# A change to a kernel

A Trainium2 kernel in Tile. Each change is traced through the code before it is run; then its result is given, and at the end why.

## The inputs

From the reference program:

~~~python
D_MODEL = 1024
BATCH = 1
SEQ = 4096
DEPTH = 1
DEC_BATCH = 1
DEC_SEQ = 32
PAST_LEN = 1024
CHUNK = 64
D_MIX = 2 * D_MODEL
SSD_WIDTH = D_MODEL
SSD_HEAD_DIM = 64
SSD_HEADS = SSD_WIDTH // SSD_HEAD_DIM
SSD_GROUPS = 2
SSD_STATE = 128
SSD_CONV_W = 4
SSD_CHUNK = CHUNK
CONV_DIM = SSD_WIDTH + 2 * SSD_GROUPS * SSD_STATE
GMLP_WIDTH = D_MIX - SSD_WIDTH
GMLP_GROUPS = 8
GMLP_GROUP_DIM = GMLP_WIDTH // GMLP_GROUPS
GMLP_CHUNK = 128
D_IN_PROJ = SSD_WIDTH + CONV_DIM + SSD_HEADS + 3 * GMLP_WIDTH
EPS = 1e-6
kernel_name = "hybrid_ssd_gmlp_stream_step"
_drawn_inputs = setup_inputs
def setup_inputs(seed: int = 0) -> dict:
    key = jax.random.key(seed)
    ks = jax.random.split(key, 24)
    f32 = jnp.float32
    nrm = lambda k, s: jax.random.normal(k, s, dtype=f32)
    dt0 = jnp.exp(jax.random.uniform(ks[10], (DEPTH, SSD_HEADS), dtype=f32,
                                     minval=np.log(1e-3), maxval=np.log(1e-1)))
    return {
        "x_prompt": nrm(ks[0], (BATCH, SEQ, D_MODEL)),
        "x_sample": nrm(ks[1], (DEC_BATCH, DEC_SEQ, D_MODEL)),
        "state_conv": nrm(ks[2], (DEPTH, DEC_BATCH, SSD_CONV_W - 1, CONV_DIM)),
        "state_ssm": 0.1 * nrm(ks[3], (DEPTH, DEC_BATCH, SSD_HEADS, SSD_HEAD_DIM, SSD_STATE)),
        "c_prompt": nrm(ks[4], (BATCH, D_MODEL)),
        "c_sample": nrm(ks[5], (DEC_BATCH, D_MODEL)),
        "w_ada": 0.3 * D_MODEL ** -0.5 * nrm(ks[6], (DEPTH, D_MODEL, 3 * D_MODEL)),
        "b_ada": 0.01 * nrm(ks[7], (DEPTH, 3 * D_MODEL)),
        "g_pre": 1.0 + 0.1 * nrm(ks[8], (DEPTH, D_MODEL)),
        "g_post": 1.0 + 0.1 * nrm(ks[9], (DEPTH, D_MODEL)),
        "w_in": D_MODEL ** -0.5 * nrm(ks[11], (DEPTH, D_MODEL, D_IN_PROJ)),
        "conv_w": SSD_CONV_W ** -0.5 * nrm(ks[12], (DEPTH, SSD_CONV_W, CONV_DIM)),
        "conv_b": 0.01 * nrm(ks[13], (DEPTH, CONV_DIM)),
        "dt_bias": dt0 + jnp.log(-jnp.expm1(-dt0)),
        "a_log": jnp.log(jax.random.uniform(ks[14], (DEPTH, SSD_HEADS), dtype=f32, minval=1.0, maxval=16.0)),
        "d_skip": 1.0 + 0.1 * nrm(ks[15], (DEPTH, SSD_HEADS)),
        "g_v": 1.0 + 0.1 * nrm(ks[16], (DEPTH, GMLP_WIDTH)),
        "beta_v": 0.01 * nrm(ks[17], (DEPTH, GMLP_WIDTH)),
        "w_s": GMLP_CHUNK ** -0.5 * nrm(ks[18], (DEPTH, GMLP_GROUPS, GMLP_CHUNK, GMLP_CHUNK)),
        "b_s": 1.0 + 0.1 * nrm(ks[19], (DEPTH, GMLP_GROUPS, GMLP_CHUNK)),
        "w_out": D_MIX ** -0.5 * nrm(ks[20], (DEPTH, D_MIX, D_MODEL)),
    }
def setup_inputs(seed=0):
    import zlib
    import numpy as np
    out = dict(_drawn_inputs(seed))
    spreads = {}
    factors = {'g_post': 3.05, 'conv_b': 2.952, 'd_skip': 8.0, 'beta_v': 5.798, 'b_s': 4.925}
    for name, (base, spread) in spreads.items():
        noise = np.random.default_rng([zlib.crc32(name.encode()), seed]).standard_normal(out[name].shape)
        drawn = base * np.exp(spread * noise) if base else spread * noise
        out[name] = __import__('jax').numpy.asarray(drawn.astype(out[name].dtype))
    for name, factor in factors.items():
        out[name] = (out[name] * factor).astype(out[name].dtype)
    return out
~~~

## The kernel

This version passes the check below. Parts that the changes do not touch are left out, as marked.

~~~python
import itertools
import math
from contextlib import ExitStack
import concourse.bass as bass
import concourse.tile as tile
from concourse import mybir
from concourse._compat import with_exitstack
from concourse.masks import make_identity
F32 = mybir.dt.float32
F16 = mybir.dt.float16
BF16 = mybir.dt.bfloat16
I32 = mybir.dt.int32
# ... lines 13 to 15 left out
P = 128
DM = 1024
KT = DM // P
HD = 64
NH = 16
EPS = 1e-6
B23 = float(2 ** 23)
V_SC = 1024.0
RSQRT_MAGIC = float(0x5F3759DF)
OFF_Z, OFF_X, OFF_B, OFF_C, OFF_DT = 0, 1024, 2048, 2304, 2560
OFF_U, OFF_V, OFF_G = 2576, 3600, 4624
R_SH, R_SC, R_GP, R_CW, R_CB, R_BV, R_GV, R_D = 0, 8, 16, 24, 72, 84, 92, 100
# ... lines 28 to 33 stand in the diff
class Work:
    pass
class Stream:
    def __init__(self, name, idx, x, y, T, Q):
        self.name, self.idx, self.x, self.y, self.T, self.Q = name, idx, x, y, T, Q
        self.nch = T // Q
        self.end = False
@with_exitstack
def hybrid_step_kernel(ctx: ExitStack, tc: tile.TileContext, io: dict, out: list):
# ... lines 43 to 50 left out
    T = 512
    NB = SEQ // T
    SB = min(3, NB - 1)
    TS = x_s.shape[0]
    prompt = Stream("p", 0, x_p, y_p[0], T, P)
    sample = Stream("s", 1, x_s, y_s[0], TS, TS)
    const = ctx.enter_context(tc.tile_pool(name="const", bufs=1))
    wk = ctx.enter_context(tc.tile_pool(name="wk", bufs=1))
    psp = ctx.enter_context(tc.tile_pool(name="psp", bufs=8, space=bass.MemoryType.PSUM))
    dram = ctx.enter_context(tc.tile_pool(name="dram", bufs=1, space=bass.MemoryType.DRAM))
    def psum(name="ps"):
        return psp.tile([P, 512], F32, tag="ps", name=name)
    def big(name):
        return wk.tile([P, DM], F32, tag="big", name=name, bufs=6)
    def wslot(shape, dt, name):
        return wk.tile(shape, dt, tag="w", name=name, bufs=4)
    def region(b, name):
        return wk.tile([P, 7, 2, 4, 256], F16, tag=f"R{b % 2}", name=name, bufs=1)
    def tmp2(st, name):
        return wk.tile([P, st.T], F32, tag="t2" + st.name, name=name, bufs=5 if st is prompt else 2)
    def small(shape, name, dt=F32, bufs=2):
        return wk.tile(shape, dt, tag="sm_" + name, name=name, bufs=bufs)
    pend = []
    clk = [0, 0]
    def later(lag, fn, *args):
        if lag == 0:
            fn(*args)
            return
        clk[1] += 1
        pend.append((clk[0] + lag, clk[1], fn, args))
    def tick():
        clk[0] += 1
        while True:
            due = sorted((p for p in pend if p[0] <= clk[0]), key=lambda p: p[:2])
            if not due:
                return
            pend.remove(due[0])
            due[0][2](*due[0][3])
# ... lines 89 to 91 left out
    def newton(dst, t, yi, a):
        nc.vector.tensor_single_scalar(yi, t.bitcast(I32), 1, op=ALU.logical_shift_right)
        nc.vector.tensor_scalar(yi, yi, -1.0, RSQRT_MAGIC, op0=ALU.mult, op1=ALU.add)
        y = yi.bitcast(F32)
        for it in range(3):
            nc.vector.tensor_mul(a, y, y)
            nc.vector.tensor_mul(a, a, t)
            nc.vector.tensor_scalar(a, a, -0.5, 1.5, op0=ALU.mult, op1=ALU.add)
            nc.vector.tensor_mul(dst if it == 2 else y, y, a)
# ... lines 101 to 113 left out
    ps = psum("ps_rows")
# ... lines 115 to 128 left out
    def phase_a(st, t0, u, lag_sq, lag, then):
        cs = (u, u + 2) if st is prompt else (0,)
        ssq = small([P, len(cs)], "ssq" + st.name)
        xt = [load_x(st, t0 + c * st.Q, st.Q, "xa") for c in cs]
        later(lag_sq, phase_a_squares, st, xt, ssq)
        later(lag, phase_a_norm, st, xt, ssq, then)
        return xt
# ... lines 136 to 139 left out
    def phase_a_norm(st, xt, ssq, then):
        Q, n, nm = st.Q, len(xt), st.name
        t = small([P, n], "nt" + nm)[0:Q]
        nc.vector.tensor_scalar(t, ssq[0:Q], 1.0 / DM, EPS, op0=ALU.mult, op1=ALU.add)
        rs = small([P, n], "nr" + nm)[0:Q]
        yi = small([P, n], "ny" + nm, I32)[0:Q]
        a = small([P, n], "na" + nm)[0:Q]
        newton(rs, t, yi, a)
        for c, x in enumerate(xt):
# ... lines 149 to 152 left out
        then(xt)
    def new_rows(st, b):
        if st is prompt:
            st.hN = region(b, "hTp")
# ... lines 157 to 163 stand in the diff
        for k in range(2):
            for c in range(n):
                i = k * n + c
                nc.tensor.transpose(ps[:, i * Q:(i + 1) * Q], xt[c][0:Q, (q + 4 * k) * P:(q + 4 * k + 1) * P],
                                    ident[0:Q, 0:Q])
        return ps
    def phase_a_split(st, ps, u, q, alt=False):
        hN, n = st.hN, 2 * P if st is prompt else st.T
        t = tmp2(prompt, "ta")
        for k in range(2):
            g, s = [x[:, st.idx, q + 4 * k:q + 4 * k + 1] for x in (gcol, scol)]
            if alt:
                nc.vector.tensor_scalar(t[:, k * n:(k + 1) * n], ps[:, k * n:(k + 1) * n], g, s, op0=ALU.mult, op1=ALU.add)
            else:
                nc.scalar.activation(t[:, k * n:(k + 1) * n], ps[:, k * n:(k + 1) * n], AF.Identity, scale=g, bias=s)
        tt = nc.vector.tensor_tensor
        if st is sample:
            tt(t[:, 2 * n:3 * n], t[:, n:2 * n], t[:, 0:n], op=ALU.subtract)
            parts = [(t[:, 0:3 * n].rearrange("p (i t) -> p i t", i=3), slice(0, 3), slice(0, n))]
        else:
            d = tmp2(prompt, "tb")
            b11, b12, b21, b22 = [t[:, i * P:(i + 1) * P] for i in range(4)]
            t2, t3, n4 = [d[:, i * P:(i + 1) * P] for i in range(3)]
            tt(t3, b22, b12, op=ALU.subtract)
            tt(t2, t3, b11, op=ALU.add)
            tt(b12, b12, b11, op=ALU.subtract)
            tt(n4, b21, t2, op=ALU.subtract)
            cs = slice(u * P, (u + 1) * P)
            parts = [(t.rearrange("p (i t) -> p i t", i=4), slice(0, 4), cs),
                     (d[:, 0:3 * P].rearrange("p (i t) -> p i t", i=3), slice(4, 7), cs)]
        for i, (src, slots, cs) in enumerate(parts):
            split(hN[:, slots, 0, q, cs], hN[:, slots, 1, q, cs], src, nc.vector if alt and i else nc.gpsimd)
    def split(hi, lo, src, eng):
        nc.scalar.activation(hi, src, AF.Copy)
        eng.tensor_tensor(lo, src, hi, op=ALU.subtract)
# ... lines 199 to 213 left out
        ps = psum("ps_ssq")
# ... lines 215 to 257 left out
    def wtile(k, s, first):
# ... lines 259 to 265 left out
        for pi in range(2):
            w0, w1 = w.f[2 * pi:2 * pi + 2]
            src = operand(s, w0[:, 0:512], w0[:, 512:1024], w1[:, 0:512], w1[:, 512:1024],
# ... lines 269 to 307 left out
    def v_tile(s, h, first):
# ... lines 309 to 320 left out
        if s == 1 and not vtmp:
            vtmp.extend(wk.tile([P, 512], F32, tag=tag, name="vtmp", bufs=n) for tag, n in (("xdtp", 1), ("xsTp", 3), ("xsTp", 3), ("xsTp", 3)))
        for qq in range(2):
            q = 2 * h + qq
            src = operand(s, vw[0][q], vw[0][q + 4], vw[1][q], vw[1][q + 4],
# ... lines 326 to 329 left out
    def o_tile(half, k2, first):
        def parts(wt):
            wf = wslot([P, 2, 512], F32, "wf")
            nc.sync.dma_start(out=wf, in_=w_out_v[:, 2 * k2:2 * k2 + 2, half * 512:half * 512 + 512])
            return [(wt[:, :, 0], wt[:, :, 1], wf)]
        return mtile(o_dram, half * 8 + k2, parts, oscale.s, first)
    order, ready = [], []
    G0 = 4
    def plan():
        def out(first, n):
            for k in range(n):
                if first and 0 <= k - G0 < KT:
                    order.append((load_wa, (2, k - G0)))
                order.append((o_tile, (k // 8, k % 8, first)))
        for b in range(NB):
            first = b == 0
# ... lines 346 to 352 stand in the diff
        while order and len(ready) < n:
            fn, args = order.pop(0)
            ready.append(fn(*args))
# ... lines 356 to 358 left out
    def mod_rows(part, kts, pg, wget):
        for kt in kts:
            wa = wget(kt)
            for half in range(2):
                nc.tensor.matmul(pg[half][0:2], sc_c[:, kt, :], wa[half],
                                 start=(kt == 0), stop=(kt == KT - 1))
    def load_wa(part, kt):
        wa = wslot([P, DM], F32, "wa")
        nc.sync.dma_start(out=wa, in_=w_ada[kt * P:(kt + 1) * P, part * DM:(part + 1) * DM])
# ... lines 368 to 370 left out
        for half in range(2):
# ... lines 372 to 412 left out
        ps = psum("ps_rows")
# ... lines 414 to 426 left out
        for half in range(2):
# ... lines 428 to 436 left out
    for half in range(2):
        vw.append([wk.tile([P, 512], F32, tag="mixp", name="vw", bufs=16) for _ in range(KT)])
# ... lines 439 to 445 left out
    ps = psum("ps_modT")
    for part in range(2):
        for ct in range(KT):
            c0 = part * 2 * KT + ct * 2
            nc.tensor.transpose(ps[:, c0:c0 + 2], mrow[part][0:2, ct * P:(ct + 1) * P], ident[0:2, 0:2])
    for part, dst, row in ((0, scol, R_SH), (1, gcol, R_SC)):
# ... lines 452 to 458 left out
    nc.vector.tensor_scalar(bnd, gcol, math.sqrt(DM), None, op0=ALU.mult)
    nc.vector.tensor_single_scalar(bnd.bitcast(I32), bnd.bitcast(I32), 0x7FFFFFFF, op=ALU.bitwise_and)
    nc.vector.tensor_single_scalar(bnd2.bitcast(I32), scol.bitcast(I32), 0x7FFFFFFF, op=ALU.bitwise_and)
# ... lines 462 to 464 left out
    ps = psum("ps_bmx")
# ... lines 466 to 469 left out
    ps = psum("ps_bm1")
# ... lines 471 to 486 left out
    sp = {}
    def sp_load(g):
        sp[g] = small([P, 2 * P], "sp")
        nc.sync.dma_start(out=sp[g], in_=sp_dram[:, g, :])
    def begin(st, kind, i):
        w, Ts = Work(), st.T
# ... lines 493 to 501 left out
        w.xp = ([wk.tile([P, Ts + 3], F32, tag="L" + st.name, name="xp", bufs=4) for _ in range(2)] if kind == "b" else
                [wk.tile([P, Ts + 3], F32, tag="xp" + st.name, name="xp", bufs=2)])
        w.ct = (8 + i, 10 + i) if kind == "b" else (i,)
        for xp, ct in zip(w.xp, w.ct):
            nc.scalar.activation(xp[:, 0:3], st.halo[:, :, ct], AF.Copy)
        w.d = [xp[:, 3:Ts + 3] for xp in w.xp]
        if kind == "p":
            w.d.append(wk.tile([P, Ts], F32, tag="zs" + st.name, name="zs", bufs=nzs))
# ... lines 510 to 534 left out
        if sample in active:
            ps_f = psum("ps_few")
            pv = ps_f[:, 0:8 * TS].rearrange("p (c a t) -> p c a t", c=4, a=2)
        for s, (name, starts, slot) in enumerate(STEPS):
# ... lines 539 to 562 left out
        if sample in active:
# ... lines 564 to 574 left out
    def conv(st, xp, ct, dst):
        Ts = st.T
# ... lines 577 to 594 left out
    def dt_stage(st):
        Q, n = st.Q, st.nch
        nm = st.name
        ps = psum("ps_dt")
# ... lines 599 to 607 left out
        tmp = tmp2(prompt, "dtt")[0:Q, 0:5 * n * NH].rearrange("q (i c h) -> q i c h", i=5, h=NH)
# ... lines 609 to 611 left out
        nc.vector.tensor_tensor(t, t, dtb[0:Q].unsqueeze(1).to_broadcast([Q, n, NH]), op=ALU.add)
# ... lines 613 to 621 left out
        nc.vector.scalar_tensor_tensor(p, p, 1.0, z, op0=ALU.add, op1=ALU.mult)
        nc.vector.tensor_scalar_max(t, t, 0.0)
# ... lines 624 to 630 stand in the diff
            return small([P, n, NH], name + nm, dt, bufs)[0:Q]
        ps = psum("ps_ac")
# ... lines 633 to 635 left out
        st.ac = t3("ac")
        nc.vector.tensor_copy(st.ac.rearrange("q c h -> q (c h)"), ps[0:Q, 0:n * NH])
        st.dc = small([P, n, NH], "dc" + nm, bufs=1)
        nc.scalar.activation(st.dc.rearrange("q c h -> q (c h)"), ps[:, 256:256 + n * NH], AF.Exp)
        st.de = t3("de")
        nc.vector.tensor_tensor(st.de, ps[0:Q, 256:256 + n * NH].rearrange("q (c h) -> q c h", h=NH),
                                st.ac, op=ALU.subtract)
        nc.scalar.activation(st.de, st.de, AF.Exp)
        later(5, dt_rows, st)
    def dt_rows(st):
        Q, n, nm = st.Q, st.nch, st.name
        ps = psum("ps_a3")
# ... lines 648 to 651 left out
        st.acd = dram.tile([NH, st.T], F32, tag="acd" + nm, name="acd" + nm, bufs=2)
# ... lines 653 to 659 left out
    def c_stage(st, g, w):
        cT = wk.tile([P, st.T], F32, tag="cT" + st.name, name="cT", bufs=2)
# ... lines 662 to 664 left out
    def bc_stage(st, g):
        Q, n, Ts, nm = st.Q, st.nch, st.T, st.name
        bT, cT = st.bT[g], st.cT[g]
        ps = psum("ps_bt")
        for c in range(n):
            nc.tensor.transpose(ps[0:Q, c * P:(c + 1) * P], bT[:, c * Q:(c + 1) * Q], ident)
        bt = wk.tile([P, n, P], F32, tag="bt" + nm, name="bt", bufs=2)
        nc.scalar.activation(bt[0:Q].rearrange("q c m -> q (c m)"), ps[0:Q, 0:n * P], AF.Copy)
        st.bt.append(bt)
        ps = psum("ps_cb")
        for c in range(n):
            sl = slice(c * Q, (c + 1) * Q)
            nc.tensor.matmul(ps[0:Q, sl], bT[:, sl], cT[:, sl], start=True, stop=True)
        cb = wk.tile([P, n, Q], F32, tag="cb" + nm, name="cb", bufs=2)
        nc.vector.tensor_tensor(cb[0:Q], ps[0:Q, 0:Ts].rearrange("q (c l) -> q c l", l=Q),
                                tri[0:Q, 0:Q].unsqueeze(1).to_broadcast([Q, n, Q]), op=ALU.mult)
        st.cb.append(cb)
    NCH = T // P
    def by_rows(ps, x, w, first, last):
        steps = [(kk, a, b) for kk in range(2) for a, b in ((0, 0), (0, 1), (1, 0))]
# ... lines 685 to 687 left out
            seq = [(c, 3 * kk + n) for kk in range(2) for ns in ((0, 1), (2,)) for c in range(NCH) for n in ns]
        for i, (c, n) in enumerate(seq):
# ... lines 690 to 695 stand in the diff
            cs = slice(ct * P, (ct + 1) * P)
            nc.tensor.matmul(pv[:, :, ct], w[:, 0, cs], x, start=(first and ct == 0), stop=False)
            nc.tensor.matmul(pv[:, 0, ct], w[:, 1, cs], x[:, 0, :], start=False, stop=(last and ct == 3))
    def by_token(ps, hi, lo):
        t = tmp2(prompt, "byt")[:, 0:4 * TS]
        nc.scalar.activation(t, lo, AF.Copy)
# ... lines 702 to 715 stand in the diff
                    acc[i, name] = psum("ps_v")
                ps, n = acc[i, name], 0
                for q in range(4):
                    for a, b in PARTS:
                        nc.tensor.matmul(ps, prompt.h[:, slot, a, q, i * P:(i + 1) * P], wt[q // 2][:, q % 2, b, :],
# ... lines 721 to 723 left out
                tick()
                tick()
            if sample in active and s in FEW:
                j, op = FEW[s]
                for q in range(4):
# ... lines 729 to 735 stand in the diff
            for j in range(2):
                ps = psum("ps_v")
                by_token(ps, ps_t[:, 4 * j * TS:4 * (j + 1) * TS], ps_t[:, (8 + 4 * j) * TS:(12 + 4 * j) * TS])
# ... lines 739 to 779 stand in the diff
        last = len(st.mix) == 15
        if not st.mix:
            st.acc = wk.tile([P, st.T], F32, tag="acc" + st.name, name="acc", bufs=1)
            nc.scalar.activation(st.acc, m, AF.Square)
        else:
            sq = tmp2(st, "sq")
            nc.scalar.activation(sq, m, AF.Square)
            if last:
                st.accb = tmp2(st, "accb").bitcast(BF16)[:, 0:st.T]
            eng = nc.vector if last and st.end else nc.gpsimd
            eng.tensor_tensor(st.accb if last else st.acc, st.acc, sq, op=ALU.add)
        st.mix[k] = m
# ... lines 792 to 813 stand in the diff
            L = w.L[hh] = w.L[hh][0:Q]
            for c in range(st.nch):
                nc.scalar.activation(L[:, c, :], L[:, c, :], AF.Relu, scale=-1.0, bias=st.ac[:, c, 2 * j + hh:2 * j + hh + 1])
        later(1, pair_exp, st, j, w)
    def pair_exp(st, j, w):
# ... lines 819 to 872 stand in the diff
                nc.tensor.matmul(ps_y[hh * HD:(hh + 1) * HD, c * Q:(c + 1) * Q],
# ... lines 874 to 887 stand in the diff
        if st is sample:
            mx = st.mx[g]
            nc.gpsimd.tensor_tensor(mx, m, mx, op=ALU.mult)
            later(3, add_mix, st, 8 + g, mx)
# ... lines 892 to 897 stand in the diff
        Q, n, Ts = st.Q, st.nch, st.T
        ps = psum("ps_sp")
        d0 = g % 4 * P
        wsT = sp[g][:, 0:P].bitcast(F16).rearrange("p (a t) -> p a t", a=2)
        for c in range(n):
# ... lines 903 to 908 stand in the diff
                                       sp[g][:, P:P + Q].unsqueeze(1).to_broadcast([P, n, Q]),
                                       op0=ALU.mult, op1=ALU.add)
    def sample_spatial(g):
        sp_load(g)
        sample.mx.append(new_mix(sample))
        spatial(sample, g, sample.mx[g])
    def finalize_mix(st):
        Ts, nm, Q, n = st.T, st.name, st.Q, st.nch
        ps = psum("ps_ms")
        nc.tensor.matmul(ps[:, 0:Ts], onesb, st.accb, start=True, stop=True)
        sb = tmp2(st, "sb")
        nc.vector.tensor_scalar_max(sb, ps[:, 0:Ts], 2.0 ** -60)
        sbi = sb.bitcast(I32)
# ... lines 922 to 924 left out
        st.msplit = []
        for i in range(16):
            later(i // 2 * 4, mix_split, st, i, st.mix[i], sb)
    def mix_split(st, i, m, sb):
# ... lines 929 to 937 stand in the diff
        st.c2 = small([P, n], "c2" + nm)[0:Q]
        t = tmp2(st, "cd")[0:Q].rearrange("q (c t) -> q c t", c=n)
        nc.vector.tensor_tensor(t, sb[0:Q].rearrange("q (c t) -> q c t", c=n),
                                ident[0:Q, 0:Q].unsqueeze(1).to_broadcast([Q, n, Q]), op=ALU.mult)
        nc.vector.tensor_reduce(st.c2, t, axis=AX.X, op=ALU.add)
        nc.vector.tensor_scalar(st.c2, st.c2, oscale.s[0:Q], None, op0=ALU.mult)
        nc.vector.tensor_mul(st.c2, st.c2, st.c2)
        nc.vector.tensor_scalar(st.c2, st.c2, EPS, None, op0=ALU.mult)
    def out_rows_last(st, c, ps):
        Q = st.Q
        t, r, a = [small([P, 1], nm)[0:Q] for nm in ("ntp", "nrp", "nap")]
        yi = small([P, 1], "nyp", I32)[0:Q]
        nc.vector.tensor_tensor(t, st.os[0:Q, c, 0:1], st.os[0:Q, c, 1:2], op=ALU.add)
        nc.vector.scalar_tensor_tensor(t, t, 1.0 / DM, st.c2[:, c:c + 1], op0=ALU.mult, op1=ALU.add)
        newton(r, t, yi, a)
# ... lines 953 to 968 stand in the diff
            w = region(i, "wl").rearrange("p i a k t -> p (i a k t)")[:, 0:8192]
            w = w.rearrange("p (j k a c) -> p j k a c", j=4, k=2, a=2)
            for k in range(4):
                nc.sync.dma_start(out=w[:, k].rearrange("p a k c -> p (a k c)"), in_=o_dram[8 + 4 * i + k])
                wt.append(w[:, k])
        st.gp = gate_row(st)
        yield
        for c in range(st.nch):
            ps = psum("ps_out")
            for k2 in range(8):
                for kk in range(2):
                    for i, (a, b) in enumerate(((0, 0), (0, 1), (1, 0))):
# ... lines 981 to 985 left out
    def out_proj(active, first, final=False):
        for st in active:
            st.os = small([P, st.nch, 2], "os" + st.name)
        ps = {}
        if final:
# ... lines 991 to 996 stand in the diff
                ps_t = psum("ps_outT")
            for k2 in range(8):
                if first and 0 <= half * 8 + k2 - G0 < KT:
                    gate_step(half * 8 + k2 - G0)
                wt = wget()
                by_rows(ps[prompt], prompt.msplit[2 * k2:2 * k2 + 2], wt, k2 == 0, k2 == 7)
                if sample in active:
                    for kk in range(2):
                        kt = 2 * k2 + kk
                        by_column(ps_t, wt[:, kk], sample.msplit[kt], kt == 0, kt == 15)
                if k2 < 7:
                    yield
            if sample in active:
                by_token(ps[sample][0], ps_t[:, 0:4 * TS], ps_t[:, 4 * TS:8 * TS])
            for st in active:
                if half == 0:
                    st.o = [big("o") for _ in range(st.nch)]
                for c in range(st.nch):
                    osl = st.o[c][0:st.Q, half * 512:half * 512 + 512]
                    nc.scalar.activation(osl, ps[st][c][0:st.Q], AF.Square,
                                         accum_out=st.os[0:st.Q, c, half:half + 1])
                    nc.scalar.activation(osl, ps[st][c][0:st.Q], AF.Copy)
            if half == 0:
                yield
        if final:
            yield from rest
# ... lines 1023 to 1029 stand in the diff
            a = small([P, n], "na" + nm)[0:Q]
            nc.vector.tensor_tensor(t, st.os[0:Q, :, 0], st.os[0:Q, :, 1], op=ALU.add)
# ... lines 1032 to 1040 stand in the diff
        nc.vector.tensor_copy(hk, st.halo.rearrange("p k c -> p (k c)"))
        ps = psum("ps_f")
        nc.tensor.transpose(ps[0:36, 0:P], hk, ident)
        hr = tmp2(prompt, "hr")[0:36, 0:P]
        nc.vector.tensor_copy(hr, ps[0:36, 0:P])
        nc.sync.dma_start(out=conv_out.rearrange("k (c p) -> (k c) p", p=P), in_=hr)
        if st is sample:
            return
        so = big("so")
        for hb in range(2):
            ps = psum("ps_f")
            for i in range(4):
                j = hb * 4 + i
                nc.tensor.transpose(ps[:, i * P:(i + 1) * P], st.H[:, j * P:(j + 1) * P], ident)
# ... lines 1055 to 1057 left out
    prompt.H = const.tile([P, DM], F32, name="Hp")
    nc.gpsimd.memset(prompt.H, 0.0)
    prompt.halo = const.tile([P, 3, 12], F32, name="halo_p")
    nc.gpsimd.memset(prompt.halo, 0.0)
    gp_dram = dram.tile([2, DM], F32, name="gp_dram")
# ... lines 1063 to 1087 left out
        for half in range(2):
# ... lines 1089 to 1102 left out
    def spatial_products():
        r_sp.extend(wk.tile([P, 4, P], F32, tag=tag, name="r_sp", bufs=1) for tag in ("xdep", "hcp"))
# ... lines 1105 to 1127 left out
    def start_sample(lag):
        st = sample
        def then(xt):
# ... lines 1131 to 1134 left out
        st.halo = const.tile([P, 3, 12], F32, name="halo_s")
# ... lines 1136 to 1139 left out
        ps = psum("ps_h")
# ... lines 1141 to 1146 left out
    def sample_state_out(j, H):
        ps = psum("ps_f")
# ... lines 1149 to 1152 left out
    def v_output():
        gv, bv = wslot([P, DM], F32, "gv"), wslot([P, DM], F32, "bv")
        nc.sync.dma_start(out=gv[0:TS], in_=io["g_v"].to_broadcast([TS, DM]))
        nc.sync.dma_start(out=bv[0:TS], in_=io["beta_v"].to_broadcast([TS, DM]))
        nc.vector.tensor_mul(gv[0:TS], gv[0:TS], sample.vn[0:TS])
        nc.vector.tensor_tensor(gv[0:TS], gv[0:TS], bv[0:TS], op=ALU.add)
        nc.gpsimd.dma_start(out=v_s_out[0, 0], in_=gv[0:TS])
    nc.vector.tensor_scalar(sc_dt, sc_dt, a_inv, None, op0=ALU.mult)
    prev = None
    if SB == 0:
        start_sample(0)
    def start_rows(b, u, lag):
        def then(xt):
# ... lines 1166 to 1173 stand in the diff
        prompt.end = b == NB - 1
        prompt.h = prompt.hN
        if b == SB:
            sample.h = sample.hN
            active.append(sample)
        if first:
            for half in range(2):
                for k in range(KT):
                    later(k // 4 + 2 * half, vscale[half].squares, k, vw[half][k])
# ... lines 1183 to 1186 left out
            later(112, oscale.total)
        if first:
# ... lines 1189 to 1212 stand in the diff
        if b + 1 == SB:
            later(20, start_sample, 12)
        for k in range(1, NSS):
            if first and k + 1 < NSS:
# ... lines 1217 to 1220 left out
            if first and b + 1 < NB and k == 8:
                for u in range(2):
                    later(6 + 13 * u, start_rows, b + 1, u, 1)
            super_step(k, active)
        if first:
            drain()
        if b == SB:
            finish(sample, conv_s[0, 0])
        prev = active
    drain()
    finish(prompt, conv_p[0, 0])
    for st in prev:
# ... lines 1233 to 1240 stand in the diff
    seq, dec = shapes["x_prompt"][1], shapes["x_sample"][1]
    return [(1, seq, DM), (1, dec, DM), (1, 1, 3, 1536), (1, 1, NH, HD, P), (1, 1, 3, 1536),
            (1, 1, NH, HD, P), (1, 1, dec, DM)]
def kernel(**inputs):
# ... lines 1245 to 1254 left out
    for i, shape in enumerate(shapes):
        outs.append(nc.dram_tensor(f"out_{i}_dram", shape, F32, kind="ExternalOutput").ap())
# ... lines 1257 to 1260 left out
~~~

## The check

Each version is built for the chip and then run in the instruction-level simulator with its race detector on. The run must end, and the outputs must be finite and agree with the reference within bounds. A version can fail by a data race, a semaphore race, a deadlock, NaN or inf, wrong values, a read of memory that it has not written, or a refusal by the build. The simulator fills memory that was never written with NaN and refuses most reads of bytes that still belong to an earlier tile. Tile gives a tile its slot at its first write; tiles of one tag take their slots in the order in which the code first writes them, while other ready work may be reordered; a deadlock over slots is found when the kernel is built.

## Change 1, to the kernel above

~~~diff
--- before.py
+++ after.py
@@ -28,6 +28,8 @@
 B11, T1, B21, B22, T2, T3, N4 = range(7)
 STEPS = [("A", True, B11), ("B", True, T1), ("A", False, T2), ("C", True, B21), ("A", False, T3),
          ("B", False, B22), ("A", False, N4)]
+STEPS_V = [("A", True, B11, 0), ("C", True, B21, 3), ("A", False, T2, 2), ("B", True, T1, 1), ("A", False, T3, 4),
+           ("B", False, B22, 5), ("A", False, N4, 6)]
 HALF = {"A": ("A", 0), "B": ("B", 0), "C": ("B", 1)}
 LEAVES = [(0, 0, False), (1, 1, False), (0, 1, False), (0, 0, True), (1, 1, True), (0, 1, True), (1, 0, False)]
 PARTS = ((0, 0), (0, 1), (1, 0))
@@ -157,7 +159,7 @@
         else:
             st.hN = wk.tile([P, 3, 2, 4, st.T], F16, tag="hTs", name="hTs", bufs=1)
     def phase_a_kt(st, xt, u, q):
-        phase_a_split(st, phase_a_transpose(st, xt, q), u, q)
+        later(1, phase_a_split, st, phase_a_transpose(st, xt, q), u, q)
     def phase_a_transpose(st, xt, q):
         Q, n = st.Q, len(xt)
         ps = psum("ps_xT")
@@ -346,7 +348,7 @@
             order.extend((wtile, (0, s, first)) for s in range(7))
             if b > 0:
                 out(b == 1, 16)
-            order.extend((v_tile, (s, h, first)) for s in range(7) for h in range(2))
+            order.extend((v_tile, (s if first else STEPS_V[s][3], h, first)) for s in range(7) for h in range(2))
             order.extend((wtile, (k, s, first)) for k in range(1, NSS) for s in range(7))
         out(NB == 1, 16 if NB - 1 == SB else 8)
     def wfetch(n):
@@ -624,7 +626,7 @@
         st.dt = t3("dt")
         nc.vector.scalar_tensor_tensor(st.dt, p, 2.0, t, op0=ALU.mult, op1=ALU.add)
         nc.vector.tensor_tensor(e, st.dt, a_bc[0:Q].unsqueeze(1).to_broadcast([Q, n, NH]), op=ALU.mult)
-        later(8, dt_cumsum, st, e)
+        later(16, dt_cumsum, st, e)
     def dt_cumsum(st, e):
         Q, n, nm = st.Q, st.nch, st.name
         def t3(name, dt=F32, bufs=1):
@@ -690,6 +692,8 @@
             kk, a, b = steps[n]
             nc.tensor.matmul(ps[c], x[kk][:, a, c * P:(c + 1) * P], w[:, kk, b, :],
                              start=(first and n == 0), stop=(last and n == 5))
+            if i % 6 == 5:
+                tick()
     def by_column(ps, w, x, first, last):
         pv = ps[:, 0:8 * TS].rearrange("p (a c t) -> p a c t", a=2, c=4)
         for ct in range(4):
@@ -702,14 +706,15 @@
         nc.vector.tensor_tensor(t, t, hi, op=ALU.add)
         for ct in range(4):
             nc.tensor.transpose(ps[0:TS, ct * P:(ct + 1) * P], t[:, ct * TS:(ct + 1) * TS], ident)
-    def v_stage(active):
+    def v_stage(active, first):
         for st in active:
             st.v = [big("v") for _ in range(st.nch)]
         acc = {}
         if sample in active:
             ps_t = psum("ps_vT")
             pv = ps_t.rearrange("p (a c t) -> p a c t", a=2, c=8)
-        for s, (name, starts, slot) in enumerate(STEPS):
+        steps = [(*x, s) for s, x in enumerate(STEPS)] if first else STEPS_V
+        for n_s, (name, starts, slot, s) in enumerate(steps):
             wt = [wget() for _ in range(2)]
             for i in range(2):
                 if starts:
@@ -729,7 +734,7 @@
                     for ct in range(4):
                         w = wt[q // 2][:, q % 2, :, ct * P:(ct + 1) * P]
                         nc.tensor.matmul(pv[:, :, 4 * j + ct], w[:, 0], sample.h[:, op, :, q, :],
-                                         start=(s == 0 and q == 0 and ct == 0), stop=False)
+                                         start=(n_s == 0 and q == 0 and ct == 0), stop=False)
                         nc.tensor.matmul(pv[:, 0, 4 * j + ct], w[:, 1], sample.h[:, op, 0, q, :],
                                          start=False, stop=(s == 6 and q == 3 and ct == 3))
         if sample in active:
@@ -739,41 +744,49 @@
                 nc.scalar.activation(sample.v[0][0:TS, j * 512:j * 512 + 512], ps[0:TS], AF.Identity,
                                      scale=sc_v[0:TS, j:j + 1])
         for st in active:
-            Q, n = st.Q, st.nch
-            mv = small([P, n, 2], "mv" + st.name)
-            for c in range(n):
-                bn = small([P, 2, 6], "bn" + st.name)
-                for half in range(2):
-                    nc.vector.bn_stats(bn[0:Q, half, :], st.v[c][0:Q, half * 512:half * 512 + 512])
-                nc.vector.bn_aggr(mv[0:Q, c, :], bn[0:Q])
-            t = small([P, n], "nt" + st.name)[0:Q]
-            r = small([P, n], "nr" + st.name)[0:Q]
-            yi = small([P, n], "ny" + st.name, I32)[0:Q]
-            a = small([P, n], "na" + st.name)[0:Q]
-            nc.vector.tensor_scalar(t, mv[0:Q, :, 1], EPS, None, op0=ALU.add)
-            newton(r, t, yi, a)
-            if st is sample:
-                st.vn = wslot([P, DM], F32, "vn")
-                nc.vector.tensor_scalar(st.vn[0:Q], st.v[0][0:Q], mv[0:Q, 0, 0:1], r[:, 0:1],
-                                        op0=ALU.subtract, op1=ALU.mult)
-            nc.vector.tensor_scalar(r, r, V_SC, None, op0=ALU.mult)
-            st.vsplit = []
-            for c in range(n):
-                later(4 * c, v_split, st, c, mv, r)
-            if st is sample:
-                st.mx = []
-                for g in range(KT):
-                    later(3 + 2 * g, sample_spatial, g)
+            mv = small([P, st.nch, 2], "mv" + st.name)
+            for c in range(st.nch):
+                later(1 + 2 * c, v_moments, st, c, mv)
+            later(1 + 2 * st.nch, v_norm, st, mv)
+    def v_moments(st, c, mv):
+        Q = st.Q
+        bn = small([P, 2, 6], "bn" + st.name)
+        for half in range(2):
+            nc.vector.bn_stats(bn[0:Q, half, :], st.v[c][0:Q, half * 512:half * 512 + 512])
+        nc.vector.bn_aggr(mv[0:Q, c, :], bn[0:Q])
+    def v_norm(st, mv):
+        Q, n = st.Q, st.nch
+        t = small([P, n], "nt" + st.name)[0:Q]
+        r = small([P, n], "nr" + st.name)[0:Q]
+        yi = small([P, n], "ny" + st.name, I32)[0:Q]
+        a = small([P, n], "na" + st.name)[0:Q]
+        nc.vector.tensor_scalar(t, mv[0:Q, :, 1], EPS, None, op0=ALU.add)
+        newton(r, t, yi, a)
+        if st is sample:
+            st.vn = wslot([P, DM], F32, "vn")
+            nc.vector.tensor_scalar(st.vn[0:Q], st.v[0][0:Q], mv[0:Q, 0, 0:1], r[:, 0:1],
+                                    op0=ALU.subtract, op1=ALU.mult)
+            v_output()
+        nc.vector.tensor_scalar(r, r, V_SC, None, op0=ALU.mult)
+        st.vsplit = []
+        for c in range(n):
+            later(3 * c, v_split, st, c, mv, r)
+        if st is sample:
+            st.mx = []
+            for g in range(KT):
+                later(4 + 2 * g, sample_spatial, g)
     def v_split(st, c, mv, r):
         Q = st.Q
         sp = st.v[c].bitcast(F16).rearrange("p (h a d) -> p h a d", h=2, a=2)
         for half in range(2):
-            t = tmp2(prompt, "vt")[0:Q]
-            nc.vector.tensor_scalar(t, st.v[c][0:Q, half * 512:half * 512 + 512], mv[0:Q, c, 0:1],
-                                    r[:, c:c + 1], op0=ALU.subtract, op1=ALU.mult)
-            nc.scalar.activation(sp[0:Q, half, 0], t, AF.Copy)
-            nc.gpsimd.tensor_tensor(sp[0:Q, half, 1], t, sp[0:Q, half, 0], op=ALU.subtract)
+            later(half, v_split_half, st, c, half, sp, mv, r)
         st.vsplit.append(sp)
+    def v_split_half(st, c, half, sp, mv, r):
+        Q = st.Q
+        t = tmp2(prompt, "vt")[0:Q]
+        nc.vector.tensor_scalar(t, st.v[c][0:Q, half * 512:half * 512 + 512], mv[0:Q, c, 0:1],
+                                r[:, c:c + 1], op0=ALU.subtract, op1=ALU.mult)
+        later(1, split, sp[0:Q, half, 0], sp[0:Q, half, 1], t, nc.gpsimd)
     def new_mix(st):
         return wk.tile([P, st.T], F32, tag="mix" + st.name, name="mix", bufs=16)
     def add_mix(st, k, m):
@@ -792,22 +805,21 @@
     def pair_x(st, j, w):
         w.xsT = wk.tile([P, st.T], F32, tag="xsT" + st.name, name="xsT", bufs=3)
         conv(st, w.xp[0], j, w.xsT)
-        lag = 15 if j == 1 else 8
-        later(lag - 8, pair_rows, st, j, w)
-        later(lag - 2, pair_decay, st, j, w)
-        later(lag, pair_xt, st, j, w)
+        lag = 7 if j == 1 else 0
+        later(lag, pair_rows, st, j, w)
+        later(lag + 4, pair_decay, st, j, w)
+        later(lag + 5, pair_xt, st, j, w)
     def pair_rows(st, j, w):
         w.L = []
         w.E = tmp2(st, "E")
         if st is sample:
             w.so = sample_state_in(j)
         for hh in range(2):
+            row = st.acd[2 * j + hh:2 * j + hh + 1, :]
             L = wk.tile([P, st.nch, st.Q], F32, tag="L" + st.name, name="L", bufs=4)
-            nc.scalar.dma_start(out=L.rearrange("p c l -> p (c l)"),
-                              in_=st.acd[2 * j + hh:2 * j + hh + 1, :].to_broadcast([P, st.T]))
+            nc.sync.dma_start(out=L.rearrange("p c l -> p (c l)"), in_=row.to_broadcast([P, st.T]))
+            nc.sync.dma_start(out=w.E[hh * HD:(hh + 1) * HD], in_=row.to_broadcast([HD, st.T]))
             w.L.append(L)
-            nc.scalar.dma_start(out=w.E[hh * HD:(hh + 1) * HD],
-                                in_=st.acd[2 * j + hh:2 * j + hh + 1, :].to_broadcast([HD, st.T]))
     def pair_decay(st, j, w):
         Q = st.Q
         for hh in range(2):
@@ -819,54 +831,58 @@
         for hh in range(2):
             nc.scalar.activation(w.L[hh], w.L[hh], AF.Exp, scale=-1.0)
         nc.scalar.activation(w.E, w.E, AF.Exp)
-        later(1, pair_mask, st, j, w)
-    def pair_mask(st, j, w):
-        for L in w.L:
-            nc.gpsimd.tensor_tensor(L, L, st.cb[j // 4][0:st.Q], op=ALU.mult)
+        for hh in range(2):
+            later(2 + hh, pair_mask, st, j, w, hh)
+    def pair_mask(st, j, w, hh):
+        nc.gpsimd.tensor_tensor(w.L[hh], w.L[hh], st.cb[j // 4][0:st.Q], op=ALU.mult)
     def pair_xt(st, j, w):
-        Q, n, Ts, nm = st.Q, st.nch, st.T, st.name
-        g = j // 4
+        Q, n = st.Q, st.nch
         ps = psum("ps_xt")
         for c in range(n):
             nc.tensor.transpose(ps[0:Q, c * P:(c + 1) * P], w.xsT[:, c * Q:(c + 1) * Q], ident)
+        later(1, pair_xdt, st, j, w, ps)
+        later(4, pair_state, st, j, w)
+    def pair_xdt(st, j, w, ps):
+        Q, n, nm = st.Q, st.nch, st.name
         w.xdt = wk.tile([P, n, P], F32, tag="xdt" + nm, name="xdt", bufs=1)[0:Q]
-        w.xde = wk.tile([P, n, P], F32, tag="xde" + nm, name="xde", bufs=1)[0:Q]
-        hs = slice(2 * j, 2 * j + 2)
-        for dst, src, f, eng in ((w.xdt, ps[0:Q, 0:n * P].rearrange("q (c m) -> q c m", c=n), st.dt, nc.vector),
-                                 (w.xde, w.xdt, st.de, nc.gpsimd)):
-            eng.tensor_tensor(dst.rearrange("q c (h p) -> q c h p", h=2),
-                              src.rearrange("q c (h p) -> q c h p", h=2),
-                              f[:, :, hs].unsqueeze(3).to_broadcast([Q, n, 2, HD]), op=ALU.mult)
-        later(4, pair_state, st, j, w)
+        pair_times(st, j, nc.vector, w.xdt, ps[0:Q, 0:n * P].rearrange("q (c m) -> q c m", c=n), st.dt)
+        later(1, pair_xde, st, j, w)
+    def pair_xde(st, j, w):
+        w.xde = wk.tile([P, st.nch, P], F32, tag="xde" + st.name, name="xde", bufs=1)[0:st.Q]
+        pair_times(st, j, nc.gpsimd, w.xde, w.xdt, st.de)
+    def pair_times(st, j, eng, dst, src, f):
+        eng.tensor_tensor(dst.rearrange("q c (h p) -> q c h p", h=2), src.rearrange("q c (h p) -> q c h p", h=2),
+                          f[:, :, 2 * j:2 * j + 2].unsqueeze(3).to_broadcast([st.Q, st.nch, 2, HD]), op=ALU.mult)
     def pair_state(st, j, w):
         n, nm = st.nch, st.name
-        g = j // 4
         ps_s = psum("ps_s")
         for c in range(n):
-            nc.tensor.matmul(ps_s[:, c * P:(c + 1) * P], st.bt[g][0:st.Q, c, :], w.xde[:, c, :],
+            nc.tensor.matmul(ps_s[:, c * P:(c + 1) * P], st.bt[j // 4][0:st.Q, c, :], w.xde[:, c, :],
                              start=True, stop=True)
         w.hc = wk.tile([P, n, P], F32, tag="hc" + nm, name="hc", bufs=1)
         if st is sample:
-            H = tmp2(prompt, "Hs")[:, 0:P]
+            w.H = tmp2(prompt, "Hs")[:, 0:P]
             ps = psum("ps_h")
             nc.tensor.transpose(ps[:, 0:P], w.so, ident)
             nc.vector.tensor_copy(w.hc[:, 0, :], ps[:, 0:P])
-            later(2, sample_state_out, j, H)
+            later(3, sample_state_out, j, w.H)
         else:
-            H = st.H[:, j * P:(j + 1) * P]
-            nc.vector.tensor_copy(w.hc[:, 0, :], H)
+            w.H = st.H[:, j * P:(j + 1) * P]
+            nc.vector.tensor_copy(w.hc[:, 0, :], w.H)
+        later(1, pair_carry, st, j, w, ps_s)
+        later(4, pair_y, st, j, w)
+    def pair_carry(st, j, w, ps_s):
+        n = st.nch
         for c in range(n):
-            nh = w.hc[:, c + 1, :] if c < n - 1 else H
+            nh = w.hc[:, c + 1, :] if c < n - 1 else w.H
             for hh in range(2):
                 hsl = slice(hh * HD, (hh + 1) * HD)
                 nc.vector.scalar_tensor_tensor(nh[:, hsl], w.hc[:, c, hsl],
                                                st.dc[:, c, 2 * j + hh:2 * j + hh + 1],
                                                ps_s[:, c * P + hh * HD:c * P + (hh + 1) * HD],
                                                op0=ALU.mult, op1=ALU.add)
-        later(4, pair_y, st, j, w)
     def pair_y(st, j, w):
-        Q, n, Ts = st.Q, st.nch, st.T
-        g = j // 4
+        Q, n = st.Q, st.nch
         ps_y = psum("ps_y")
         for c in range(n):
             for hh in range(2):
@@ -874,14 +890,19 @@
                                  w.xdt[:, c, hh * HD:(hh + 1) * HD], w.L[hh][:, c, :], start=True, stop=True)
         ps_o = psum("ps_o")
         for c in range(n):
-            nc.tensor.matmul(ps_o[:, c * Q:(c + 1) * Q], w.hc[:, c, :], st.cT[g][:, c * Q:(c + 1) * Q],
+            nc.tensor.matmul(ps_o[:, c * Q:(c + 1) * Q], w.hc[:, c, :], st.cT[j // 4][:, c * Q:(c + 1) * Q],
                              start=True, stop=True)
-        m = new_mix(st)
+        later(1, pair_sum, st, j, w, ps_y, ps_o)
+    def pair_sum(st, j, w, ps_y, ps_o):
+        Ts = st.T
+        w.m = m = new_mix(st)
         nc.vector.scalar_tensor_tensor(m, w.xsT, cols[:, R_D + j:R_D + j + 1], ps_y[:, 0:Ts], op0=ALU.mult, op1=ALU.add)
         nc.vector.tensor_tensor(w.E, ps_o[:, 0:Ts], w.E, op=ALU.mult)
-        nc.gpsimd.tensor_tensor(m, m, w.E, op=ALU.add)
-        nc.gpsimd.tensor_tensor(m, m, w.d[1], op=ALU.mult)
-        later(3, add_mix, st, j, m)
+        later(2, pair_gate, st, j, w)
+    def pair_gate(st, j, w):
+        nc.gpsimd.tensor_tensor(w.m, w.m, w.E, op=ALU.add)
+        nc.gpsimd.tensor_tensor(w.m, w.m, w.d[1], op=ALU.mult)
+        later(3, add_mix, st, j, w.m)
     def group_u(st, g, w):
         m = w.d[0]
         nc.gpsimd.tensor_tensor(m, m, w.d[1], op=ALU.mult)
@@ -892,6 +913,8 @@
             return
         mx = tmp2(st, "mx")
         spatial(st, g, mx)
+        later(2, group_mixed, st, g, m, mx)
+    def group_mixed(st, g, m, mx):
         (nc.vector if st.end and g == 7 else nc.gpsimd).tensor_tensor(m, m, mx, op=ALU.mult)
         later(3, add_mix, st, 8 + g, m)
     def spatial(st, g, mx):
@@ -903,6 +926,9 @@
             for i, (a, b) in enumerate(((0, 0), (0, 1), (1, 0))):
                 nc.tensor.matmul(ps[:, c * Q:(c + 1) * Q], st.vsplit[c][0:Q, g // 4, a, d0:d0 + P],
                                  wsT[0:Q, b, 0:Q], start=(i == 0), stop=(i == 2))
+        later(1, spatial_offset, st, g, mx, ps)
+    def spatial_offset(st, g, mx, ps):
+        Q, n, Ts = st.Q, st.nch, st.T
         nc.vector.scalar_tensor_tensor(mx.rearrange("p (c t) -> p c t", c=n),
                                        ps[:, 0:Ts].rearrange("p (c t) -> p c t", c=n),
                                        gvc[:, g:g + 1],
@@ -929,9 +955,7 @@
         t = tmp2(st, "ms")
         nc.vector.tensor_tensor(t, m, sb, op=ALU.mult)
         sp = m.bitcast(F16).rearrange("p (a t) -> p a t", a=2)
-        nc.scalar.activation(sp[:, 0, :], t, AF.Copy)
-        eng = nc.gpsimd if i % 2 else nc.vector
-        eng.tensor_tensor(sp[:, 1, :], t, sp[:, 0, :], op=ALU.subtract)
+        later(1, split, sp[:, 0, :], sp[:, 1, :], t, nc.gpsimd if i % 2 else nc.vector)
         st.msplit.append(sp)
     def mix_eps(st, sb):
         Q, n, nm = st.Q, st.nch, st.name
@@ -953,16 +977,39 @@
         o = st.o[c][0:Q]
         for half, src in ((0, o[:, 0:512]), (1, ps)):
             sl = slice(half * 512, half * 512 + 512)
-            nc.vector.scalar_tensor_tensor(o[:, sl], src, r, st.gp[0:Q, sl], op0=ALU.mult, op1=ALU.mult)
+            nc.vector.scalar_tensor_tensor(o[:, sl], src, r, st.gp[half], op0=ALU.mult, op1=ALU.mult)
             residual(st, c, o[:, sl], sl)
     def residual(st, c, o, sl):
         rs = slice(st.t0o + c * st.Q, st.t0o + (c + 1) * st.Q)
         nc.gpsimd.dma_start(out=o, in_=st.x[rs, sl], accum_op=ALU.add)
         nc.sync.dma_start(out=st.y[rs, sl], in_=o)
+    def residual_rows(st):
+        st.xr = {}
+        tags = [("L", T + 3, 4)] * 4 + [("xsT", T, 3)] * 3 + [("xdt", T, 1)]
+        for i, (tag, n, bufs) in enumerate(tags):
+            c, half = divmod(i, 2)
+            t = wk.tile([P, n], F32, tag=tag + "p", name="xr", bufs=bufs)[:, 0:512]
+            nc.sync.dma_start(out=t, in_=st.x[st.t0o + c * P:st.t0o + (c + 1) * P, half * 512:half * 512 + 512])
+            st.xr[c, half] = t
+    def out_rows(st, c, r):
+        Q = st.Q
+        o = st.o[c][0:Q]
+        for half in range(2):
+            sl = slice(half * 512, half * 512 + 512)
+            nc.vector.scalar_tensor_tensor(o[:, sl], o[:, sl], r[:, c:c + 1], st.gp[half], op0=ALU.mult, op1=ALU.mult)
+            if st is prompt:
+                nc.vector.tensor_tensor(o[:, sl], o[:, sl], st.xr[c, half], op=ALU.add)
+        if st is sample:
+            residual(st, c, o, slice(0, DM))
+            return
+        nc.gpsimd.dma_start(out=st.y[st.t0o + c * Q:st.t0o + (c + 1) * Q, :], in_=o)
     def gate_row(st):
-        g = wslot([P, DM], F32, "gp")
-        nc.sync.dma_start(out=g[0:st.Q], in_=gp_dram[st.idx:st.idx + 1, :].to_broadcast([st.Q, DM]))
-        return g
+        gp = []
+        for half, tag in enumerate(("xde", "hc")):
+            g = wk.tile([P, T], F32, tag=tag + "p", name="gp", bufs=1) if st is prompt else tmp2(prompt, "gp")
+            nc.sync.dma_start(out=g[0:st.Q], in_=gp_dram[st.idx:st.idx + 1, half * 512:half * 512 + 512].to_broadcast([st.Q, 512]))
+            gp.append(g[0:st.Q, 0:512])
+        return gp
     def out_last_half(st):
         wt = []
         for i in range(2):
@@ -991,6 +1038,10 @@
             rest = out_last_half(prompt)
             next(rest)
         for half in range(1 if final else 2):
+            if half == 1:
+                residual_rows(prompt)
+                for st in active if not first else ():
+                    st.gp = gate_row(st)
             for st in active:
                 ps[st] = [psum("ps_out") for _ in range(st.nch)]
             if sample in active:
@@ -1023,7 +1074,8 @@
             return
         for st in active:
             Q, n, nm = st.Q, st.nch, st.name
-            st.gp = gate_row(st)
+            if first:
+                st.gp = gate_row(st)
             t = small([P, n], "nt" + nm)[0:Q]
             r = small([P, n], "nr" + nm)[0:Q]
             yi = small([P, n], "ny" + nm, I32)[0:Q]
@@ -1032,9 +1084,7 @@
             nc.vector.scalar_tensor_tensor(t, t, 1.0 / DM, st.c2, op0=ALU.mult, op1=ALU.add)
             newton(r, t, yi, a)
             for c in range(n):
-                o = st.o[c][0:Q]
-                nc.vector.scalar_tensor_tensor(o, o, r[:, c:c + 1], st.gp[0:Q], op0=ALU.mult, op1=ALU.mult)
-                residual(st, c, o, slice(0, DM))
+                out_rows(st, c, r)
         yield
     def finish(st, conv_out):
         hk = tmp2(prompt, "hk")[:, 0:36]
@@ -1166,8 +1216,8 @@
             if u == 0:
                 new_rows(prompt, b)
             for q in range(4):
-                later(1 + (3 if b == 1 else 6) * q, phase_a_kt, prompt, xt, u, q)
-        phase_a(prompt, b * T, u, lag, lag + 3, then)
+                later((1 if b == 1 else 8) + (3 if b == 1 else 6) * q, phase_a_kt, prompt, xt, u, q)
+        phase_a(prompt, b * T, u, lag, lag + 4, then)
     for b in range(NB):
         first = b == 0
         active = [prompt]
@@ -1189,24 +1239,21 @@
             dt_stage(prompt)
         outs = out_proj(prev, b == 1) if prev is not None else iter(())
         for st in prev or ():
-            later(6, finalize_mix, st)
+            later(9, finalize_mix, st)
         if not first and b + 1 < NB:
-            later(2, start_rows, b + 1, 0, 10)
-            later(40, start_rows, b + 1, 1, 6)
+            later(2, start_rows, b + 1, 0, 6)
+            later(32, start_rows, b + 1, 1, 4)
         super_step(0, active)
         if not first:
             for st in active:
                 later(4, dt_stage, st)
         for _ in outs:
-            for _ in range(4):
-                tick()
+            pass
         if first:
             later(12, spatial_products)
             later(16, stage_squares, 1)
             later(20, stage_scale, 1)
-        v_stage(active)
-        if b == SB:
-            v_output()
+        v_stage(active, first)
         for st in active:
             st.mix = {}
             st.t0o = b * T if st is prompt else 0
@@ -1233,8 +1280,7 @@
         finalize_mix(st)
     tick()
     for _ in out_proj(prev, NB == 1, sample not in prev):
-        for _ in range(4):
-            tick()
+        tick()
 _INS = ["x_prompt", "x_sample", "state_conv", "state_ssm", "c_prompt", "c_sample", "w_ada", "b_ada", "g_pre",
         "g_post", "w_in", "conv_w", "conv_b", "dt_bias", "a_log", "d_skip", "g_v", "beta_v", "w_s", "b_s", "w_out"]
 def _outs(shapes):
~~~

### Trace

1. Hunks in order:
 - `STEPS_V`: new product order for v.
 - `phase_a_kt`: split delayed one tick, holding `ps_xT`.
 - `plan`: v tile order for b > 0.
 - `dt_cumsum`: lag 8 to 16, holding `e`.
 - `by_rows`: a tick every 6 matmuls.
 - `v_stage`: takes `first`, start flag by `n_s`.
 - `v_moments`/`v_norm`/`v_split_half`: v statistics and splits become callbacks.
 - pair chain: cut into finer callbacks, DMAs moved to the sync queue.
 - `group_mixed`, `spatial_offset`: delayed.
 - `mix_split`: split one tick later.
 - `residual_rows`, `out_rows`, `gate_row`: tags Lp, xsTp, xdtp, xdep, hcp and t2p reused.
 - `out_proj`: `residual_rows` and `gp` at half 1.
 - start lags and finalize lag (6 to 9); callers' ticks removed.

2. Does the weight order match its consumption? For b > 0 the plan emits s = 0,3,2,1,4,5,6, h inner, and `v_stage` unpacks the same fourth field and calls `wget` twice per step. For b = 0 both use natural order. Name, start flag and slot agree per s: s=3 is ("C", True, B21) and s=1 is ("B", True, T1) in both lists. Matched.

3. Is the reordered sum still valid? A accumulates at s 0,2,4,6, B at 1,5, C at 3; those relative orders hold, and B starts before `B22`. The evacuation at 721 to 723 is left out. `LEAVES`, if indexed by s, gives 00 write at 0 and add at 3; 01 write at 2 and add at 5; 11 write at 1 and add at 4; 10 write at 6. In the new order every write precedes its add. A at s=2 does not depend on B. Consistent on the printed data.

4. Sample v: the bank-clearing start was `s == 0` and is now `n_s == 0`; the first entry has s = 0 in both lists. The PSUM rule that only the first matmul in a bank clears its bits still holds. s=6 remains last. C is needed before B, so no more banks are live: at most 6 plus `ps_vT`.

5. Could out-projection matmuls be emitted before their split? `mix_split` for pair k2 runs at F+4·k2 and its split at F+4·k2+1. In `by_rows` 24 matmuls (4 chunks × 6) give 4 ticks, at i = 5, 11, 17, 23, the same 4 per k2 that the caller supplied. With F = 9 and S ticks in `super_step(0)`, S must be at least 10, where 7 sufficed with the one-tick split and F = 6. The tick lines of `super_step` are left out; seven steps with two ticks each would already give 14. Probably met.

6. The end path can be counted. `finalize_mix` runs `mix_split` 0 and 1 inline (lag 0), their splits at +1; `tick()` runs them. k2=0 reads ready data. Then 4 ticks inside and 1 by the caller: k2=1 starts at 6, its splits are due at 5; k2=7 starts at 36, due at 29. Ordered.

7. Does finalize still follow the last `add_mix`? Pair chain before: xt 8, state 12, y 16, add 19. Now: xt 5, state 9, y 13, `pair_sum` 14, `pair_gate` 16, add 19. Unchanged. Group chain grows from 3 to 5 ticks, finalize moves by 3. The margin does not shrink.

8. Pair order by ticks: rows 0, decay 4, exp 5, masks 7 and 8, xdt 6, xde 7, state 9, carry 10, y 13. Every producer is emitted before its reader. `w.H` is written by carry at 10 and `sample_state_out` reads at 12. `pair_times` with a PSUM source runs on `nc.vector`; GpSimd gets only SBUF, which is what the Trainium skill's PSUM page requires.

9. v callbacks. Prompt: moments at 1,3,5,7, norm at 9, `v_split` at 9,12,15,18, last split at 20. Half 0's f16 pair fills bytes 0..2047 of v, exactly the 512 fp32 it replaces, so half 1 is intact when read one tick later. Sample: norm at 3, splits by 5, `sample_spatial` from 7 with g=0. The vn read precedes the overwrite. Whether the prompt's first `spatial` comes after tick 20 depends on `super_step` lines left out.

10. Do the borrowed tags deadlock? `residual_rows` takes four Lp, three xsTp and one xdtp; prompt `gp` takes xdep and hcp, all released by `out_rows` at the end of half 1. A pair first-writing xde inside that window would wait on out matmuls behind it. The pairs of the previous block must be in `mix` before finalize, and the new block's pairs come with k ≥ 1, after `outs` is exhausted. The kind "b" L tiles are convolved about 32 ticks earlier. `vtmp` and `r_sp` belong to b = 0. No such writer is seen.

11. t2s has 2 slots: sb is held and `mix_split` of i=0 and i=1 fall in one tick, so the second ms waits for the first. The first's release is a split whose DVE half is emitted after the waiting write. That split needs only ms0 and m, so it is ready work that may be placed ahead. No cycle. On t2p, sb, two dtt, and two ms fill 5; ta waits for the ms splits, which need no t2p slot. Sample `gp` takes two at half 1, after sb's last split at about 38.

12. `big`, 6 slots: xa1 two, o four, plus sample o at b=4 waits for xa1's transposes, which need only PSUM and PE. Before, xa1 lived to tick 68, now to 66 (32+8+8+18).

13. Shapes: `st.gp[half]` is [Q,512]; `xr` is [128,512] from a 515-wide L tile cut to 512; the final path uses `st.gp[half]` too and reaches no `xr`. `t0o` is still the previous block's during `outs`. `gp_dram` is complete by b ≥ 2, and b = 1 still loads at the end.

14. No fault follows from the printed lines. The riskiest new access is the out matmul reading `msplit` whose split is now a tick later; at the end it is closed by the `tick()` after `finalize_mix` for k2=0 and by the ticks counted in step 6 for the later k2, and in the loop by the unprinted tick count of `super_step`. The remaining risk is a slot deadlock on t2s or a group reading v too early. The forecast is that it passes.

Verdict before the run: it passes the check (chance of passing: 76 in 100).

### Result

The version passed the check. It also gave the right result on a Trainium2 chip.

## Why change 1 passed

A near version produced NaN or inf:

~~~text
NonfiniteError: gp_dram_648 has 65536 nan elements, 100%
~~~

From that version to this one:

~~~diff
--- before.py
+++ after.py
@@ -1041,5 +1041,5 @@
             if half == 1:
                 residual_rows(prompt)
-                for st in active:
+                for st in active if not first else ():
                     st.gp = gate_row(st)
             for st in active:
@@ -1075,4 +1075,6 @@
         for st in active:
             Q, n, nm = st.Q, st.nch, st.name
+            if first:
+                st.gp = gate_row(st)
             t = small([P, n], "nt" + nm)[0:Q]
             r = small([P, n], "nr" + nm)[0:Q]
~~~

The easiest place to break is the gate load moved to the start of half 1. `gate_row` reads `gp_dram`, and the gate is still being computed while the first out-projection runs: `if first and 0 <= half * 8 + k2 - G0 < KT` calls `gate_step` with 0 to 3 in half 0 (k2 4 to 7) and 4 to 7 in half 1 (k2 0 to 3). At `if half == 1:` four of the eight steps are therefore not yet emitted. The line that writes `gp_dram` is left out, but the message shows that nothing this load read had been written.

The near version used `for st in active:` there. Its message, `gp_dram_648 has 65536 nan elements, 100%`, fits one prompt load: 128 rows × 512 columns = 65536, all unwritten memory filled with NaN.

This version uses `for st in active if not first else ():` and restores `if first: st.gp = gate_row(st)` after both halves, where the earlier kernel loaded the gate. Later calls read a gate finished during that first call, so the early load is safe for them. The rule is from the code and the message: a load must be emitted after the writes it needs, since a read traced first has no write to wait for. The prompt's tags `xde` and `hc` were allocated in time, as the run ended.

The trace in hindsight. Step 13 holds the deciding fact, "b = 1 still loads at the end", but gives no `gate_step` count; step 14 names the `msplit` read as riskiest instead of this load.

False: step 1, "callers' ticks removed": the last caller keeps one `tick()`, which step 6 itself counts. Step 5, "where 7 sufficed": the earlier split ran inline at lag 0 after `later(6, finalize_mix, st)`, so 6 ticks sufficed; 10 now is right.

Steps 3, 5, 9 and 10 rested on left-out lines: the `LEAVES` use, the tick count of `super_step`, the order of the first `spatial`, and later pair writers. The pass settles these for this input, and the `t2s` doubt of step 11; the chip result was also right.

To carry over. When a load from a DRAM scratch row is hoisted ahead of a loop, count which loop trips still produce that row on the first call, and keep the late load for that call.
